# A change to a kernel

A Trainium2 kernel in Tile. Each change is traced through the code before it is run; then its result is given, and at the end why.

## The inputs

From the reference program:

~~~python
D_MODEL = 1024
BATCH = 1
SEQ = 512
DEPTH = 2
DEC_BATCH = 8
DEC_SEQ = 8
PAST_LEN = 4096
PAGE_SIZE = 128
N_AB = (DEPTH + 1) // 2
N_CONV = DEPTH // 2
A_HEADS = 8
A_HEAD_DIM = 64
A_WIDTH = A_HEADS * A_HEAD_DIM
DECAY_LORA = 64
AAA_LORA = 64
GATE_LORA = 128
A_PROJ = 3 * A_WIDTH + DECAY_LORA + AAA_LORA + GATE_LORA
A_SPLITS = (A_WIDTH, 2 * A_WIDTH, 3 * A_WIDTH, 3 * A_WIDTH + DECAY_LORA, 3 * A_WIDTH + DECAY_LORA + AAA_LORA)
A_GN_EPS = 64e-5
B_HEADS = 8
B_HEAD_DIM = 64
B_WIDTH = B_HEADS * B_HEAD_DIM
B_PROJ = 4 * B_WIDTH
RET_CHUNK = 128
ROPE_BASE = 10000.0
B_GN_EPS = 1e-5
CONV_W = 3
D_FF = 4 * D_MODEL
LN_EPS = 1e-5
ALPHA = (2.0 * DEPTH) ** 0.25
BETA = (8.0 * DEPTH) ** -0.25
kernel_name = 'hybrid_rwkv7_retnet_shortconv_step'
_first_inputs = setup_inputs
_narrow_inputs = setup_inputs
~~~

The reference program's inputs, by name, type and shape:

~~~text
x_prompt: float32 [1, 512, 1024]
x_sample: float32 [8, 8, 1024]
state_shift: float32 [1, 8, 1792]
state_wkv: float32 [1, 8, 8, 64, 64]
state_ret: float32 [1, 8, 8, 64, 64]
state_conv: float32 [1, 8, 2, 1024]
w_in_ab: float32 [1, 1024, 3840]
mu_a: float32 [1, 1792]
w0: float32 [1, 512]
w2: float32 [1, 64, 512]
a0: float32 [1, 512]
a2: float32 [1, 64, 512]
g2: float32 [1, 128, 512]
k_k: float32 [1, 512]
k_a: float32 [1, 512]
r_k: float32 [1, 8, 64]
lnx_g: float32 [1, 512]
lnx_b: float32 [1, 512]
gn_g: float32 [1, 512]
gn_b: float32 [1, 512]
w_out_ab: float32 [1, 1024, 1024]
w_in_conv: float32 [1, 1024, 3072]
conv_w: float32 [1, 3, 1024]
w_out_conv: float32 [1, 1024, 1024]
ln1_g: float32 [2, 1024]
ln1_b: float32 [2, 1024]
ln2_g: float32 [2, 1024]
ln2_b: float32 [2, 1024]
w_up: float32 [2, 1024, 4096]
w_down: float32 [2, 4096, 1024]
~~~

## The kernel

This version passes the check below. Parts that the changes do not touch are left out, as marked.

~~~python
import copy
from contextlib import ExitStack
import numpy as np
import concourse.bacc as bacc
import concourse.bass as bass
import concourse.tile as tile
from concourse import mybir
from concourse.bass_utils import run_bass_kernel_spmd
F32 = mybir.dt.float32
F32R = mybir.dt.float32r
AF = mybir.ActivationFunctionType
ALU = mybir.AluOpType
PSUM = bass.MemoryType.PSUM
P = 128
NT = 576
# ... lines 16 to 19 left out
class Trunk:
# ... lines 21 to 59 left out
    def parts(self, hi, lo, src):
        n = src.shape[1]
        c = self.chunk if len(src.shape) == 3 and n > 4 else n
        for i in range(0, n, c):
            s = slice(i, i + c)
            a = self.nc.scalar.copy(hi[:, s], src[:, s])
            b = self.nc.vector.tensor_tensor(out=lo[:, s], in0=src[:, s], in1=hi[:, s].bitcast(F32), op=ALU.subtract)
# ... lines 67 to 72 left out
    def ensure_(self, u, half=False):
        nc = self.nc
        u = min(u, self.nu - 1)
        while self.done <= u:
            if self.done in self.pairs:
# ... lines 78 to 81 left out
                for _ in self.half: pass
# ... lines 83 to 127 left out
    def mm(self, acc, u, k, x, g, first, last):
        s = slice(g * GN, (g + 1) * GN)
# ... lines 130 to 135 left out
    def gemm(self, u0, n, x, evac, head=0, tail=0, after=None, early=False, far=0):
# ... lines 137 to 142 left out
        for i, (js, g) in enumerate(slots):
# ... lines 144 to 152 left out
            accs = [self.p_acc.tile([P, GN], F32, tag="acc", name="acc") for _ in js]
# ... lines 154 to 161 left out
    def gemm7(self, u, x7, evac):
        for _ in self.steps7(u, x7, evac): pass
    def steps7(self, u, x7, evac, begun=False):
# ... lines 165 to 169 left out
        l, r = slice(0, GN), slice(GN, NT)
# ... lines 171 to 177 left out
        V, G = nc.vector, nc.gpsimd
        nc.scalar.copy(s1, product(0))
# ... lines 180 to 184 left out
        nc.scalar.copy(s5, product(3))
        add(V, u3, product(4), ta[:, r])
        add(G, ta[:, r], ta[:, r], s5)
        add(V, ta[:, r], product(5), ta[:, r])
        evac(0, ta)
        add(G, tb[:, r], u3, s5)
# ... lines 191 to 202 left out
    def ln_add(self, st, m, g, r, a, first):
        nc, cf = self.nc, self.cfg[st['n'], g]
        V, G = nc.vector, nc.gpsimd
        st[g, m] = r
        if m == 0:
# ... lines 208 to 214 left out
            nc.scalar.copy(c, ps)
            for x in range(KT):
                t = st['x'][x][:, g * GN:(g + 1) * GN]
                e = G if x in cf['pg'] else V
# ... lines 219 to 224 left out
        self.ln_sum(st, 's', m, g, r, cf['ds'], cf['sv'])
        t = self.p_tmp.tile([P, GN], F32, tag="t", name="lt", bufs=self.tb)
# ... lines 227 to 247 left out
    def ln_finish(self, st, g, par, out, last=False):
# ... lines 249 to 252 left out
        nc.scalar.copy(mn, mean)
# ... lines 254 to 301 left out
def consts():
# ... lines 303 to 308 left out
    d['ident'] = np.eye(128)
# ... lines 310 to 334 left out
    d['cd'] = np.exp(lg[hp] * 128.0)
    d['cds'] = np.exp(lg[hp] * 8.0)
    n1 = ('ident', 'id64', 'ob', 'ob2', 'st_p', 'in_p', 'st_s', 'in_s', 'ob16', 'cu', 'cus', 'bm')
# ... lines 338 to 340 left out
    for names in (n1, n2, [k for k in d if k not in n1 + n2]):
        o, cols = {}, 0
        for k in names:
            o[k] = (cols, d[k].shape[1])
            cols += d[k].shape[1]
# ... lines 346 to 357 left out
SCB = 4
# ... lines 359 to 362 left out
def beside(*gens):
    t, now = [[0.0, i, g] for i, g in enumerate(gens)], 0.0
# ... lines 365 to 373 left out
class Mixers:
# ... lines 375 to 377 left out
        self.bufs = {'hd': 2, 'e': 4, 'kr': 2, 'w6': 1}
# ... lines 379 to 381 left out
    def ld_consts(self):
# ... lines 383 to 385 left out
        self.C = {k: t[:, o:o + w] for k, (o, w) in self.coff[0].items()}
        po, pn = par_off()
        self.par = {k: self.T.par[:, o:o + w] for k, (o, w) in po.items()}
        lw = self.c.tile([P, 3, 512], F32, name='lw')
        nc.gpsimd.dma_start(lw, self.io['lw'])
        self.w2, self.a2, self.g2 = lw[:, 0], lw[:, 1], lw[:, 2]
        self.sho = self.c.tile([P, 14, 9], F32, name='sho')
        nc.gpsimd.dma_start(self.sho[:, :, 1:9], self.io['sh0'])
        self.ha0 = self.c.tile([P, 4], F32, name='ha0')
        self.omm = self.c.tile([P, 14], F32, name='omm')
        self.hka = self.c.tile([P, 4], F32, name='hka')
        self.omka = self.c.tile([P, 4], F32, name='omka')
        V = nc.vector
        V.tensor_scalar(out=self.ha0, in0=self.par['a0'], scalar1=0.5, scalar2=None, op0=ALU.mult)
        V.tensor_scalar(out=self.omm, in0=self.par['mu'], scalar1=-1.0, scalar2=1.0, op0=ALU.mult, op1=ALU.add)
        V.tensor_scalar(out=self.hka, in0=self.par['ka'], scalar1=0.5, scalar2=None, op0=ALU.mult)
        V.tensor_scalar(out=self.omka, in0=self.par['ka'], scalar1=-0.5, scalar2=1.0, op0=ALU.mult, op1=ALU.add)
    def ld_consts2(self):
        nc = self.nc
        cs = [self.e('kr'), self.e('kr')]
        for t, (o, w) in zip(cs, self.coff[1].values()):
            nc.scalar.dma_start(t, self.io['cst2'][:, o:o + w])
        t = self.m.tile([P, 9, 3, 64], F32, tag='b3', name='cst3', bufs=1).rearrange('p a b c -> p (a b c)')
        nc.scalar.dma_start(t[:, 0:self.io['cst3'].shape[1]], self.io['cst3'])
        self.C.update(cos=cs[0], sin=cs[1])
        self.C.update({k: t[:, o:o + w] for k, (o, w) in self.coff[2].items()})
    def new_set(self, pool, i):
        self.ls = pool.tile([P, 9, 3, 64], F32, name=f'la{i}')
        self.la, self.sv = self.ls[:, :, 0:2], self.ls[:, :, 2]
        self.lr = pool.tile([P, 2, 9, 2, 64], F32, name=f'lr{i}')
        self.uv = pool.tile([P, 2, 9, 64], F32, name=f'uv{i}')
        self.y8 = pool.tile([P, 64], F32, name=f'ye{i}')
        self.la8 = pool.tile([P, 2, 64], F32, name=f'lae{i}')
        self.sv8 = pool.tile([P, 2, 64], F32, name=f'sve{i}')
        self.os = pool.tile([P, 64], F32, name=f'os{i}')
    def act(self, *a, **k):
        self.tabled.append(self.nc.scalar.activation(*a, **k))
    def mxt(self):
        return self.mx.tile([P, 512], F32, tag='mx', name='mx')
# ... lines 425 to 435 stand in the diff
        accs = []
        for g in range(2):
            acc = self.acc2.tile([P, GN], F32, tag='acc2', name='acc2')
            for k in range(KT):
                T.mm(acc, u, k, self.xs, g, k == 0, k == KT - 1)
            accs.append(acc)
            yield g, acc
        del T.split[u]
    def shift(self, u, m, dst):
        nc = self.nc
        mu, om = self.par['mu'][:, m:m + 1], self.omm[:, m:m + 1]
        for g, acc in self.proj(u):
            nc.scalar.activation(dst[:, GN * g:GN * (g + 1)], acc, AF.Copy, scale=om)
            if g == 0:
                last = self.m.tile([P, 1], F32, tag='last', name='last', bufs=2)
                nc.scalar.copy(last, acc[:, GN - 1:GN])
                nc.vector.scalar_tensor_tensor(out=dst[:, 1:GN], in0=acc[:, 0:GN - 1], scalar=mu, in1=dst[:, 1:GN], op0=ALU.mult, op1=ALU.add)
                continue
            nc.vector.scalar_tensor_tensor(out=dst[:, GN:GN + 1], in0=last, scalar=mu, in1=dst[:, GN:GN + 1], op0=ALU.mult, op1=ALU.add)
            nc.vector.scalar_tensor_tensor(out=dst[:, GN + 1:512], in0=acc[:, 0:511 - GN], scalar=mu, in1=dst[:, GN + 1:512], op0=ALU.mult, op1=ALU.add)
            a3 = acc[:, 512 - GN:576 - GN].rearrange('p (b t) -> p b t', b=8)
            d3 = dst[:, 512:576].rearrange('p (b t) -> p b t', b=8)
            nc.vector.scalar_tensor_tensor(out=d3[:, :, 1:8], in0=a3[:, :, 0:7], scalar=mu, in1=d3[:, :, 1:8], op0=ALU.mult, op1=ALU.add)
            nc.vector.scalar_tensor_tensor(out=d3[:, :, 0], in0=self.sho[:, m, 1:9], scalar=mu, in1=d3[:, :, 0], op0=ALU.mult, op1=ALU.add)
            nc.scalar.copy(self.sho[:, m], acc[:, 511 - GN::8])
    def lora(self, u):
        nc = self.nc
        self.lt, self.tw, self.gd = self.e('lt'), self.e('tw'), self.e('gd')
        self.shift(u, 12, self.lt)
        nc.gpsimd.memset(self.tw[64:128], 1.0)
        self.act(self.tw[0:64], self.lt[0:64], AF.Tanh)
# ... lines 467 to 470 left out
    def bmm(self, lhsT, rhs, w=NT):
        r = []
        for o in range(0, w, GN):
            n = min(GN, w - o)
            ps = self.mxt()[:, 0:n]
            self.nc.tensor.matmul(ps, lhsT=lhsT, rhs=rhs[:, o:o + n], start=True, stop=True)
            r.append((slice(o, o + n), ps))
        return r
    def rsqrt(self, v):
        V, n = self.nc.vector, v.shape[-1]
        y = self.m.tile([P, n], F32, tag='rsy', name='rsy', bufs=2)
        a = self.m.tile([P, n], F32, tag='rsa', name='rsa', bufs=2)
        V.tensor_scalar(out=y.bitcast(I32), in0=v.bitcast(I32), scalar1=-0.5, scalar2=float(0x5f3759df), op0=ALU.mult, op1=ALU.add)
# ... lines 484 to 505 left out
    def reloadA(self, p):
# ... lines 507 to 509 left out
        vt = self.m.tile([P, 64 + NT], F32, tag='v', name='v', bufs=2)
        self.nc.gpsimd.memset(vt[:, 0:64], 0.0)
        self.nc.sync.dma_start(vt[:, 64:], self.sp[f'vA{p}'])
        return k, r, vt
    def pre(self, p, k, r, vt):
        nc, par, C = self.nc, self.par, self.C
        V, A, G = nc.vector, nc.scalar, nc.gpsimd
        m = self.m
        pc = slice(p, p + 1)
        cols = slice(128 * p, 128 * (p + 1))
        v = vt[:, 64:]
        c9 = lambda t_: t_.rearrange('p (c t) -> p c t', c=9)
        b8 = lambda t_: t_.rearrange('p (b t) -> p b t', b=8)
        Pv = self.e()
        Pi = m.tile([P, 592], F32, tag='pi', name='pi', bufs=1)
        Pp, Ps = Pi[:, 0:520].rearrange('p (c t) -> p c t', t=65), Pi[:, 520:592].rearrange('p (b t) -> p b t', t=9)
        G.memset(Pp[:, :, 0], 1.0)
        G.memset(Ps[:, :, 0], 1.0)
        a = self.e()
        kn = self.e()
        def decay():
            z = self.mxt()
            for j in range(4):
                nc.tensor.matmul(z[:, 128 * j:128 * (j + 1)], lhsT=self.tw[:, 128 * j:128 * (j + 1)], rhs=self.w2[:, cols], start=True, stop=True)
            zs = self.mxt()[0:64, 0:128]
            nc.tensor.matmul(zs, lhsT=self.tw[:, 512:576], rhs=self.w2[:, cols], start=True, stop=True)
            s = self.e('w6', 640)
            self.act(s[:, 0:512], z, AF.Tanh, scale=0.5)
            self.act(s[0:64, 512:640], zs, AF.Tanh, scale=0.5)
            V.tensor_scalar(out=s[:, 0:512], in0=s[:, 0:512], scalar1=1.0, scalar2=None, op0=ALU.add)
            V.tensor_scalar(out=s[0:64, 512:640], in0=s[0:64, 512:640], scalar1=1.0, scalar2=None, op0=ALU.add)
            yield 4
            cm = self.mxt()
            for j in range(4):
                nc.tensor.matmul(cm[:, 128 * j:128 * (j + 1)], lhsT=s[:, 128 * j:128 * (j + 1)], rhs=C['cu'], start=True, stop=True)
            self.act(Pp[:, :, 1:65], cm.rearrange('p (c t) -> p c t', c=8), AF.Exp, scale=-0.5 * EC)
            self.act(Pv[:, 0:512], cm, AF.Exp, scale=0.5 * EC)
            yield 4
            cs = self.mxt()[:, 0:64]
            nc.tensor.matmul(cs, lhsT=s[0:64, 512:640], rhs=C['cus'][0:64], start=True, stop=True)
# ... lines 550 to 556 stand in the diff
            A.activation(kn, k, AF.Square, scale=par['kk'][:, pc])
            ss = m.tile([P, 10], F32, tag='ss', name='ss', bufs=2)
            G.memset(ss, 1.0)
            sp = self.mxt()
            for w in range(5):
                n = 128 if w < 4 else 64
                nc.tensor.matmul(sp[0:n, 2 * w:2 * w + 2], lhsT=kn[:, 128 * w:128 * w + n], rhs=C['ob2'], start=True, stop=True)
            V.tensor_scalar(out=ss[:, 0:8], in0=sp[:, 0:8], scalar1=1e-24, scalar2=None, op0=ALU.max)
            V.tensor_scalar(out=ss[0:64, 8:10], in0=sp[0:64, 8:10], scalar1=1e-24, scalar2=None, op0=ALU.max)
            yield 3
            self.rsqrt(ss)
            yield 3
            rb = self.e('rb', 640)
            G.tensor_copy(rb.rearrange('p (w t) -> p w t', t=64), ss[:, :, None].to_broadcast([P, 10, 64]))
            yield 2
            rp = self.mxt()
            for w in range(4):
                nc.tensor.transpose(rp[:, 128 * w:128 * (w + 1)], rb[:, 128 * w:128 * (w + 1)], C['ident'])
            rq = self.mxt()[:, 0:64]
            nc.tensor.transpose(rq, rb[0:64, 512:640], C['ident'][0:64, 0:64])
            V.scalar_tensor_tensor(out=kn[:, 0:512], in0=k[:, 0:512], scalar=par['kk'][:, pc], in1=rp, op0=ALU.mult, op1=ALU.mult)
            V.scalar_tensor_tensor(out=kn[:, 512:576], in0=k[:, 512:576], scalar=par['kk'][:, pc], in1=rq, op0=ALU.mult, op1=ALU.mult)
            yield 1
        yield from beside(knorm(), decay())
        yield 1, 'b3'
        yield 1, 'set' + str(p % 2)
        b3 = m.tile([P, 9, 3, 64], F32, tag='b3', name='b3', bufs=1)
        la = self.la
        hr = (slice(0, 64), slice(64, 128))
        V.scalar_tensor_tensor(out=la[:, 0:8, 0], in0=Pp[:, :, 0:64], scalar=-1.0, in1=c9(kn)[:, 0:8], op0=ALU.mult, op1=ALU.mult)
        V.scalar_tensor_tensor(out=b8(la[:, 8, 0]), in0=Ps[:, :, 0:8], scalar=-1.0, in1=b8(kn[:, 512:576]), op0=ALU.mult, op1=ALU.mult)
        V.scalar_tensor_tensor(out=kn, in0=a, scalar=1.0, in1=kn, op0=ALU.add, op1=ALU.mult)
        for h in range(2):
            q = hr[h]
            V.scalar_tensor_tensor(out=b3[q, :, 2 * h], in0=c9(kn)[q], scalar=0.5, in1=c9(Pv)[q], op0=ALU.mult, op1=ALU.mult)
        yield 3
        A.activation(a, a, AF.Identity, scale=self.hka[:, pc], bias=self.omka[:, pc])
        G.tensor_tensor(out=k, in0=k, in1=a, op=ALU.mult)
        V.tensor_tensor(out=b3[:, :, 1], in0=c9(k), in1=c9(Pv), op=ALU.mult)
        V.tensor_tensor(out=la[:, 0:8, 1], in0=c9(r)[:, 0:8], in1=Pp[:, :, 1:65], op=ALU.mult)
        V.tensor_tensor(out=b8(la[:, 8, 1]), in0=b8(r[:, 512:576]), in1=Ps[:, :, 1:9], op=ALU.mult)
        yield 3
        pcl = m.tile([P, 16], F32, tag='pcl', name='pcl', bufs=2)
        G.tensor_copy(pcl[:, 0:8], Pp[:, :, 64])
        G.tensor_copy(pcl[:, 8:16], Ps[:, :, 8])
        V.scalar_tensor_tensor(out=k, in0=r, scalar=par['rk'][:, pc], in1=k, op0=ALU.mult, op1=ALU.mult)
        return la, b3, pcl
    def bonus(self, p, k, v):
        y = self.y[p] = self.e(f'y{p % 2}')
        for sl, ps in self.bmm(self.C['ob'], k):
            self.nc.vector.tensor_tensor(out=y[:, sl], in0=ps, in1=v[:, sl], op=ALU.mult)
        yield 3
    def stage(self, p, la, b3, pcl, vt):
        nc, C = self.nc, self.C
        V, A, G = nc.vector, nc.scalar, nc.gpsimd
        m = self.m
        hr = (slice(0, 64), slice(64, 128))
        lp = m.tile([P, 2, 9, 64], F32, tag='lp', name='lp', bufs=2)
        lr, sv, uv = self.lr, self.sv, self.uv
        for cc, st, inn in ((range(0, 4), 'st_p', 'in_p'), (range(4, 8), 'st_p', 'in_p'), (range(8, 9), 'st_s', 'in_s')):
# ... lines 617 to 627 stand in the diff
        for h in range(2):
            q = hr[h]
            G.tensor_tensor(out=b3[q, 0:8, h:h + 2], in0=b3[q, 0:8, h:h + 2],
                            in1=pcl[q, 0:8, None, None].to_broadcast([64, 8, 2, 64]), op=ALU.mult)
            b8 = b3[q, 8, h:h + 2].rearrange('p s (c t) -> p s c t', c=8)
            G.tensor_tensor(out=b8, in0=b8, in1=pcl[q, None, 8:16, None].to_broadcast([64, 2, 8, 8]), op=ALU.mult)
        d1 = self.dr.tile([8, 9, 16, 16], F32, tag='d1', name='d1', bufs=4)
        d2 = self.dr.tile([2, 8, 9, 16, 16], F32, tag='d2', name='d2', bufs=4)
        S = nc.sync
        for hb in range(8):
# ... lines 638 to 652 stand in the diff
            n = 4 if w0 < 7 else 2
            ps = self.mxt().rearrange('p (i t) -> p i t', i=4)
            for i in range(n):
                w = w0 + i
                k = 128 if w < 8 else 64
                nc.tensor.transpose(ps[0:k, i], vt[:, 64 + 64 * w:64 + 64 * w + k], C['ident'])
            lo = max(w0, 0)
            A.copy(uv[0:64, 1, lo:w0 + n], ps[0:64, lo - w0:n, 64:128])
            n0 = min(n, 8 - w0)
            A.copy(uv[64:128, 0, w0 + 1:w0 + 1 + n0], ps[64:128, 0:n0, 0:64])
        for h in range(2):
            o = hr[1 - h]
            G.tensor_copy(self.la8[o, h], lp[o, h, 8])
            G.tensor_copy(self.sv8[o, h], uv[o, h, 8])
        self.done.append(p)
        yield SD[5]
        ps = self.mxt().rearrange('p (c t) -> p c t', c=8)
        for c in range(8):
            for q in hr:
                self.tr(ps[q, c], la[q, c, 0], q)
        px = self.mxt().rearrange('p (c t) -> p c t', c=8)
        for c in range(8):
            for h in range(2):
                o = hr[1 - h]
                nc.tensor.matmul(px[hr[h], c], lhsT=lp[o, h, c], rhs=uv[o, h, c], start=True, stop=True)
        A.copy(la[:, 0:8, 0], ps)
        V.tensor_copy(sv[:, 0:8], px)
        yield 2
        return lp, lr, sv, uv, d1, d2
    def inverse(self, p, lp, d1, d2):
        nc, C = self.nc, self.C
        V, A, G = nc.vector, nc.scalar, nc.gpsimd
        m = self.m
        S = nc.sync
        hr = (slice(0, 64), slice(64, 128))
# ... lines 688 to 691 left out
        X = m.tile([P, 512], F32, tag='tt', name='X', bufs=1)[0:72, 0:256]
        S.dma_start(LX, d1.rearrange('b c s t -> (b c) (s t)'))
# ... lines 694 to 696 left out
        G.tensor_copy(XT.rearrange('p (j t) -> p j t', j=16), X.rearrange('p (t j) -> p j t', j=16))
        for i, (x, t0) in enumerate(((X, self.T0), (XT, self.Y0))):
            S.dma_start(d2[i].rearrange('b c s t -> (b c) (s t)'), x)
            for hb in range(8):
                h, b = divmod(hb, 4)
                S.dma_start(t0[16 * hb:16 * hb + 16, :, h, 16 * b:16 * b + 16], d2[i, hb, 0:8 + i].rearrange('c s t -> s c t'))
        lm = m.tile([P, 512], F32, tag='tt', name='lm', bufs=1).rearrange('p (c t) -> p c t', c=8)
        for h, q in enumerate(hr):
            G.tensor_tensor(out=lm[q], in0=lp[q, h, 0:8], in1=C['ob16'][q, None, :].to_broadcast([64, 8, 64]), op=ALU.mult)
            A.copy(self.lro[q], self.lr[q, h, 0:8])
        yield VT[3]
        bd = lambda x, c: x[:, c].rearrange('p h t -> p (h t)')
        ps = self.mxt().rearrange('p (i t) -> p i t', i=8)
        for c in range(8):
            nc.tensor.matmul(ps[:, c], lhsT=bd(self.T0, c), rhs=lm[:, c], start=True, stop=True)
        for h, q in enumerate(hr):
            A.copy(self.mb[q, :, h], ps[q])
        for h, q in enumerate(hr):
            G.tensor_copy(self.y8[q], self.Y0[q, 8, h])
# ... lines 716 to 718 left out
        for n in range(4):
            for j in range(0, 8, 4):
                ps = self.mxt().rearrange('p (i x t) -> p i x t', i=4, x=2)
                for i in range(4):
                    nc.tensor.matmul(ps[:, i], lhsT=bd(self.mb if n < 3 else self.Y0, j + i), rhs=v[:, j + i], start=True, stop=True)
                cs = slice(j, j + 4)
                if n < 3:
                    V.tensor_tensor(out=self.vv[:, cs], in0=ps, in1=rhs[:, cs], op=ALU.add)
                else:
                    for h, q in enumerate(hr):
                        A.copy(self.mb[q, cs, h], ps[q, :, 0])
                        V.tensor_copy(self.uv[q, h, cs], ps[q, :, 1])
# ... lines 731 to 733 left out
        V, nb = self.nc.vector, 16
# ... lines 735 to 750 left out
    def scan(self, p, pcl, lp):
        nc, C = self.nc, self.C
        V, A, G = nc.vector, nc.scalar, nc.gpsimd
        la, lr, sv, uv = self.la, self.lr, self.sv, self.uv
        hr = (slice(0, 64), slice(64, 128))
        S, m = self.wkvo[:, p], self.m
        f8 = lambda: self.mxt().rearrange('p (c t) -> p c t', c=8)
        G.tensor_tensor(out=la[:, 0:8, 0], in0=C['id64'][:, None, :].to_broadcast([P, 8, 64]), in1=pcl[:, 0:8, None].to_broadcast([P, 8, 64]), op=ALU.mult)
        for j in range(0, 8, 4):
            ps = self.mxt().rearrange('p (c x t) -> p c x t', c=4, x=2)
            for i in range(4):
                nc.tensor.matmul(ps[:, i], lhsT=self.mb[:, j + i].rearrange('p h t -> p (h t)'), rhs=self.lro[:, j + i], start=True, stop=True)
            d = la[:, j:j + 4]
            V.tensor_tensor(out=d, in0=ps, in1=d, op=ALU.add)
        yield -1, 'inv'
        yield SD[1]
        ps = f8()
        for c in range(8):
            for h in range(2):
                nc.tensor.matmul(ps[hr[h], c], lhsT=lr[:, h, c, 0], rhs=uv[:, h, c], start=True, stop=True)
        A.copy(sv[:, 1:8], ps[:, 0:7])
        A.copy(S, ps[:, 7])
        yield SD[2]
        yield 1, 'ch'
        ch = self.pc.tile([P, 512], F32, tag='ch', name='ch', bufs=1).rearrange('p (c t) -> p c t', c=8)
        for c in range(1, 8):
            for q in hr:
                nc.tensor.matmul(ch[q, c], lhsT=la[q, c, 0], rhs=sv[q, c], start=True, stop=True)
            d = sv[:, c + 1] if c < 7 else S
            V.tensor_tensor(out=d, in0=ch[:, c], in1=d, op=ALU.add)
            yield SD[3]
        yield -1, 'ch'
        yield 1, 'po'
# ... lines 784 to 792 stand in the diff
        nc, C = self.nc, self.C
        V, A, G = nc.vector, nc.scalar, nc.gpsimd
        la, lr, uv, ot = self.la, self.lr, self.uv, self.os
        la8, sv8 = self.la8, self.sv8
        m = self.m
        hr = (slice(0, 64), slice(64, 128))
        yield 1, 's0'
        s0 = m.tile([P, 8, 64], F32, tag='s0', name='s0', bufs=1)
        nc.gpsimd.dma_start(s0, self.io['wkv0'][:, p])
        yield 3
        u0 = self.mxt()[:, 0:128].rearrange('p (b x t) -> p b x t', b=8, x=2)
        for b in range(8):
            for h in range(2):
                q = hr[h]
                nc.tensor.matmul(u0[q, b], lhsT=s0[q, b], rhs=la[q, 8, :, 8 * b:8 * b + 8], start=True, stop=True)
        A.copy(ot.rearrange('p (b t) -> p b t', b=8), u0[:, :, 1])
        for h in range(2):
            q = hr[h]
            A.copy(la8[q, h].rearrange('p (b t) -> p b t', b=8), u0[q, :, 0])
            G.tensor_copy(sv8[q, h], C['id64'][q])
        yield 4
        X = self.mxt()[:, 0:64]
        for h in range(2):
            nc.tensor.matmul(X[hr[h]], lhsT=la8[:, h], rhs=sv8[:, h], start=True, stop=True)
        xs = m.tile([P, 64], F32, tag='rot', name='x8', bufs=2)
        A.copy(xs, X)
        U = self.mxt()[:, 0:64]
        for h in range(2):
            nc.tensor.matmul(U[hr[h]], lhsT=self.y8[hr[h]], rhs=xs[hr[h]], start=True, stop=True)
        A.copy(uv[hr[0], 0, 8], U[hr[0]])
        V.tensor_copy(uv[hr[1], 1, 8], U[hr[1]])
        yield 4
        O = self.mxt()[:, 0:64]
        for h in range(2):
            nc.tensor.matmul(O[hr[h]], lhsT=uv[:, h, 8], rhs=lr[:, h, 8, 1], start=True, stop=True)
        V.tensor_tensor(out=ot, in0=O, in1=ot, op=ALU.add)
# ... lines 829 to 839 stand in the diff
        nc.sync.dma_start(self.outs['swkv'][:, p], s0)
        yield -1, 's0'
        yield 4
    def hnorm(self, po, oT, eps, gam, bet, lock):
        nc, C = self.nc, self.C
        V, A, G = nc.vector, nc.scalar, nc.gpsimd
        m = self.m
        dt = self.e('hd', 640)
        d = dt.rearrange('p (w h t) -> p w h t', w=5, h=2)
        d3 = dt.rearrange('p (w t) -> p w t', w=10)
        sm = m.tile([P, 10], F32, tag='hs', name='hs', bufs=3)
        pb = self.mxt()[0:64, 0:128].rearrange('p (h t) -> p h t', h=2)
        nc.tensor.transpose(pb.rearrange('p h t -> p (h t)'), oT, C['ident'])
        G.memset(sm, 0.0)
        G.memset(d[64:128, 4], 0.0)
        p8 = po.rearrange('p w h t -> p (w h) t')
        V.tensor_reduce(out=sm[:, 0:8], in_=p8, axis=AX.X, op=ALU.add)
        V.tensor_reduce(out=sm[0:64, 8:10], in_=pb, axis=AX.X, op=ALU.add)
        V.tensor_scalar(out=sm, in0=sm, scalar1=1.0 / 64, scalar2=None, op0=ALU.mult)
        V.tensor_tensor(out=d3[:, 0:8], in0=p8, in1=sm[:, 0:8, None].to_broadcast([P, 8, 64]), op=ALU.subtract)
        V.tensor_tensor(out=d[0:64, 4], in0=pb, in1=sm[0:64, 8:10, None].to_broadcast([64, 2, 64]), op=ALU.subtract)
        yield HD[0]
        A.activation(p8, d3[:, 0:8], AF.Square)
        A.activation(pb, d[0:64, 4], AF.Square)
        vr = m.tile([P, 10], F32, tag='hs', name='hv', bufs=3)
        G.memset(vr, 0.0)
        V.tensor_reduce(out=vr[:, 0:8], in_=p8, axis=AX.X, op=ALU.add)
        V.tensor_reduce(out=vr[0:64, 8:10], in_=pb, axis=AX.X, op=ALU.add)
        V.tensor_scalar(out=vr, in0=vr, scalar1=1.0 / 64, scalar2=eps, op0=ALU.mult, op1=ALU.add)
        for l in lock: yield -1, l
        yield HD[1]
        self.rsqrt(vr)
        yield HD[2]
        V.tensor_tensor(out=d3, in0=d3, in1=vr[:, :, None].to_broadcast([P, 10, 64]), op=ALU.mult)
        yield 1
        ps = self.mxt()
        for w in range(4):
            nc.tensor.transpose(ps[:, 128 * w:128 * (w + 1)], d[:, w].rearrange('p h t -> p (h t)'), C['ident'])
        pb = self.mxt()[:, 0:64]
        nc.tensor.transpose(pb, d[0:64, 4].rearrange('p h t -> p (h t)'), C['ident'][0:64, 0:64])
# ... lines 880 to 882 left out
    def ya(self, p, po):
        nc, par, C = self.nc, self.par, self.C
        V, A, G = nc.vector, nc.scalar, nc.gpsimd
        m = self.m
        pc = slice(p, p + 1)
        hr = (slice(0, 64), slice(64, 128))
# ... lines 889 to 891 left out
        pb = self.mxt()[:, 0:64]
        for q in hr:
            self.tr(pb[q], self.os[q], q)
        V.tensor_reduce(out=sm[:, 0:8], in_=po, axis=AX.X, op=ALU.add)
        V.tensor_reduce(out=sm[:, 8:9], in_=pb, axis=AX.X, op=ALU.add)
        V.tensor_scalar(out=sm, in0=sm, scalar1=1.0 / 64, scalar2=None, op0=ALU.mult)
        V.tensor_tensor(out=d[:, 0:8], in0=po, in1=sm[:, 0:8, None].to_broadcast([P, 8, 64]), op=ALU.subtract)
        V.tensor_scalar(out=d[:, 8], in0=pb, scalar1=sm[:, 8:9], scalar2=None, op0=ALU.subtract)
        yield HD[0]
        A.activation(po, d[:, 0:8], AF.Square)
        A.activation(pb, d[:, 8], AF.Square)
        vr = m.tile([P, 10], F32, tag='hs', name='hv', bufs=3)[:, 0:9]
        V.tensor_reduce(out=vr[:, 0:8], in_=po, axis=AX.X, op=ALU.add)
        V.tensor_reduce(out=vr[:, 8:9], in_=pb, axis=AX.X, op=ALU.add)
        V.tensor_scalar(out=vr, in0=vr, scalar1=1.0 / 64, scalar2=A_EPS, op0=ALU.mult, op1=ALU.add)
        yield -1, 'po'
# ... lines 908 to 911 left out
        V.tensor_tensor(out=d, in0=d, in1=vr[:, :, None].to_broadcast([P, 9, 64]), op=ALU.mult)
        yield 1
        ps = self.mxt()
        for c in range(8):
            for q in hr:
                self.tr(ps[q, 64 * c:64 * c + 64], d[q, c], q)
        pb = self.mxt()[:, 0:64]
        for q in hr:
# ... lines 920 to 924 left out
        V.tensor_tensor(out=y, in0=dt, in1=y, op=ALU.add)
        for sl, ps in self.bmm(self.g2[:, 128 * p:128 * (p + 1)], self.gd):
            V.tensor_tensor(out=y[:, sl], in0=ps, in1=y[:, sl], op=ALU.mult)
# ... lines 928 to 930 left out
    def spill(self, u, name):
        t = self.e('stg')
        for g, acc in self.proj(u):
            self.nc.scalar.copy(t[:, GN * g:GN * (g + 1)], acc)
# ... lines 935 to 937 left out
    def ret_front(self, p):
        nc, C = self.nc, self.C
        V, A, G = nc.vector, nc.scalar, nc.gpsimd
# ... lines 941 to 945 left out
        vt = self.m.tile([P, 640], F32, tag='v', name='rvt', bufs=2)
        kt = self.e(('rb', 'w6')[p % 2], 640)
        if p < 2: self.y[4 + p] = self.e(('lt', 'tw')[p])
        g = self.y[4 + p]
        nc.sync.dma_start(g, self.sp[f'g{p}'])
        for nm, t in (('q', vt), ('k', kt)):
# ... lines 952 to 954 left out
        for x, t in zip(xs, (vt, kt)):
            V.tensor_tensor(out=t[:, 0:NT], in0=t[:, 0:NT], in1=C['sin'], op=ALU.mult)
            G.tensor_tensor(out=x, in0=x, in1=C['cos'], op=ALU.mult)
            V.tensor_tensor(out=x, in0=x, in1=t[:, 0:NT], op=ALU.add)
            yield 2
        self.act(vt[:, 0:NT], g, AF.Tanh, scale=0.5)
        v = kt[:, 0:NT]
        nc.sync.dma_start(v, self.sp[f'v{p}'])
        V.scalar_tensor_tensor(out=g, in0=vt[:, 0:NT], scalar=1.0, in1=g, op0=ALU.add, op1=ALU.mult)
        vt = vt.rearrange('p (c t) -> p c t', c=5)
        for x, nm in zip(xs, ('qd', 'kd')):
            c = C[nm][:, 128 * p:128 * (p + 1)]
            x4 = x[:, 0:512].rearrange('p (c t) -> p c t', c=4)
            G.tensor_tensor(out=x4, in0=x4, in1=c[:, None, :].to_broadcast([P, 4, 128]), op=ALU.mult)
            x8 = x[:, 512:576].rearrange('p (c t) -> p c t', c=8)
            G.tensor_tensor(out=x8, in0=x8, in1=c[:, None, 0:8].to_broadcast([P, 8, 8]), op=ALU.mult)
        yield 3
        kt = kt.rearrange('p (c t) -> p c t', c=5)
        lg = log_gamma()
        for src, dst, kd in ((v, vt, 0), (xs[1], kt, 1)):
            ps = self.mxt().rearrange('p (c t) -> p c t', c=4)
            for c in range(4):
                nc.tensor.transpose(ps[:, c], src[:, 128 * c:128 * (c + 1)], C['ident'])
            pq = self.mxt()[0:64, 0:128]
            nc.tensor.transpose(pq, src[:, 512:576], C['ident'])
            if kd:
                for h in range(2):
                    g = lg[2 * p + h]
                    A.activation(dst[:, 0:4, 64 * h:64 * h + 64], ps[:, :, 64 * h:64 * h + 64], AF.Copy, scale=float(np.exp(128 * g)))
                    A.activation(dst[0:64, 4, 64 * h:64 * h + 64], pq[:, 64 * h:64 * h + 64], AF.Copy, scale=float(np.exp(8 * g)))
            else:
                A.copy(dst[:, 0:4], ps)
                A.copy(dst[0:64, 4], pq)
            yield 2
        return xs + [vt, kt]
    def ret_back(self, p, q, k, vt, kt):
        nc, C, par = self.nc, self.C, self.par
        V, A, G = nc.vector, nc.scalar, nc.gpsimd
        m = self.m
# ... lines 994 to 1007 stand in the diff
            yield 2
        lk = ('ch', 'po')[p % 2]
        yield 1, lk
# ... lines 1011 to 1032 stand in the diff
                ps = self.mxt()[0:64, 0:64]
                nc.tensor.matmul(ps, lhsT=k[hr[h], 512:576], rhs=q[hr[h], 512:576], start=True, stop=True)
# ... lines 1035 to 1042 stand in the diff
            for h in range(2):
                nc.tensor.matmul(ps[hr[h]], lhsT=vt[0:64, 4, 64 * h:64 * h + 64], rhs=ss[:, h], start=True, stop=True)
            V.tensor_tensor(out=ot, in0=ot, in1=ps, op=ALU.add)
            yield 3
# ... lines 1047 to 1057 stand in the diff
        yield from beside(scan(), sample(), state())
        dn = yield from self.hnorm(po, ot, B_EPS, par['gng'][:, p:p + 1], par['gnb'][:, p:p + 1], (lk,))
        y = self.y[4 + p]
        V.scalar_tensor_tensor(out=y, in0=y, scalar=0.5, in1=dn, op0=ALU.mult, op1=ALU.mult)
        self.done.append(f'ret{p}')
def set_na(a, b):
    global SEQ, PROJ
    B = [('B', p, j) for p in range(4) for j in range(4)]
    s = lambda p: [('S', p, j) for j in range(3)]
    SEQ = [('A', 0, j) for j in range(3)] + s(1) + B[:a] + s(2) + B[a:a + b] + s(3) + B[a + b:]
    PROJ = [{'B': (14, 18, 22, 26)}.get(k, (4, 0, 8, 0))[j] + p for k, p, j in SEQ]
set_na(4, 1)
def wtile(w):
    K, M = w.shape
    return w.reshape(K // 1024, 8, 128, M // 128, 128).transpose(0, 3, 2, 1, 4).reshape(-1, 128, 1024)
def col(v):
    return v.reshape(-1, 128).T
def prep(inp):
    c = np.ascontiguousarray
    X = np.concatenate([inp['x_prompt'].reshape(512, 1024), inp['x_sample'].reshape(64, 1024)])
    d = {}
    d['x'] = X.T.reshape(8, 128, 576).transpose(1, 0, 2)
    t = wtile(inp['w_in_ab'][0])
    order = [12, 13]
    order += PROJ
    ws = [t[order], wtile(inp['w_out_ab'][0])]
    def mlp(l):
        up = wtile(inp['w_up'][l]); dn = wtile(inp['w_down'][l]).reshape(4, 8, 128, 1024)
        for q in range(4): ws.extend([up[8*q:8*q+8], dn[q]])
    mlp(0)
    t = wtile(inp['w_in_conv'][0])
# ... lines 1089 to 1097 left out
    lw[1, 64:] = inp['a2'][0]
# ... lines 1099 to 1152 left out
def drive(tc, *gens):
# ... lines 1154 to 1157 left out
    tc.cur_priority = base + max(p for _, p in SCHEDULE) + 10000
CFG = {(n, g): dict(ds=() if n else tuple(range(8)), dq=() if n else tuple(range(8)), sv=(7,), qv=(7,), pg=(1, 2, 3, 4, 5, 6, 7), mulv=(0, 3, 6), affv=()) for n in range(4) for g in range(2)}
# ... lines 1160 to 1168 left out
class Wout:
# ... lines 1170 to 1173 left out
    def weights(self, m, k0, n, keep=False):
# ... lines 1175 to 1177 left out
        self.nc.scalar.copy(hi, t)
# ... lines 1179 to 1182 left out
    def part(self, ks, first):
        nc, T = self.nc, self.T
        h = {}
        for i, k in enumerate(ks):
# ... lines 1187 to 1191 left out
            nc.scalar.copy(h[k][0], y)
            nc.gpsimd.tensor_tensor(out=h[k][1], in0=y, in1=h[k][0].bitcast(F32), op=ALU.subtract)
            yield 1
        for m in range(8):
            accs = [self.acc.tile([P, GN], F32, tag='wa', name='wa') for _ in range(2)]
            for j in range(0, len(ks), 2):
                n = min(2, len(ks) - j)
                hi, lo = self.weights(m, ks[j], n)
                for g, a in enumerate(accs):
                    for x in range(n):
                        T.mm3(a, hi[:, P * x:P * (x + 1)], lo[:, P * x:P * (x + 1)], *[c[:, GN * g:GN * (g + 1)] for c in h[ks[j + x]]], j + x == 0, j + x == len(ks) - 1)
            for g, a in enumerate(accs):
# ... lines 1204 to 1211 left out
def build(tc, i, o, coff):
    nc = tc.nc
    T = Trunk(tc, i['w'], ahead=2)
    with ExitStack() as es:
# ... lines 1216 to 1223 left out
        with ExitStack() as s1:
            M = Mixers(T, i, o, coff)
# ... lines 1226 to 1252 left out
            M1 = copy.copy(M)
            M1.new_set(sets, 1)
            T.ensure(0)
            for k in range(KT):
                t = (M, M1)[k // 4].lr.rearrange('p a b c d -> p (a b c d)')[:, NT * (k % 4):NT * (k % 4 + 1)]
                (nc.gpsimd if k % 2 else nc.scalar).dma_start(t, i['x'][:, k])
                nc.scalar.copy(M.xs[k][0], t)
# ... lines 1260 to 1262 left out
            MB = copy.copy(M)
            for n in ('ls', 'la', 'lr', 'sv', 'uv', 'y8', 'la8', 'sv8', 'os'):
                setattr(MB, n, getattr(M1, n))
            R = copy.copy(M)
            R.reto = R.m.tile([P, 4, 64], F32, name='reto', bufs=1)
            B0, B1 = copy.copy(M), copy.copy(MB)
            B0.mx = B1.mx = mxb
            se = ExitStack()
            def projs():
                for n, (kind, p, j) in enumerate(SEQ):
                    if kind == 'A':
                        M.proj_A(p, j, 2 + n)
                    elif kind == 'S':
# ... lines 1276 to 1291 left out
            def pres():
                for p in range(4):
                    X = (M, MB)[p % 2]
                    yield lambda: p < 2 or p - 2 in M.done
                    if p < 1:
                        yield lambda: len(M.ready) > p
                        k, r, vt = M.ready[p]
                    else:
                        yield lambda: f'A2{p}' in M.sp
                        k, r, vt = M.reloadA(p)
                    pr[p] = (yield from X.pre(p, k, r, vt)) + (vt,)
                    if p > 1: yield lambda: f'ya{p - 2}' in M.done
                    yield from X.bonus(p, k, vt[:, 64:])
                    M.done.append(f'bonus{p}')
            def stages():
                for p in range(4):
                    yield lambda: p in pr
                    la, b3, pcl, vt = pr[p]
                    st[p] = (pcl, (yield from (M, MB)[p % 2].stage(p, la, b3, pcl, vt)))
            pr = {}
            def back(p):
                X = (B0, B1)[p % 2]
                yield lambda: p in st
                pcl, (lp, lr, sv, uv, d1, d2) = st[p]
                yield from X.inverse(p, lp, d1, d2)
                M.done.append(f'inv{p}')
                po = yield from X.scan(p, pcl, lp)
                yield lambda: f'sam{p}' in M.done
                yield lambda: f'bonus{p}' in M.done
                yield from X.ya(p, po)
# ... lines 1322 to 1336 left out
            def wout():
                for n, (ks, ns) in enumerate(WP):
# ... lines 1339 to 1346 left out
            RF = copy.copy(R)
# ... lines 1348 to 1350 left out
            nc.sync.dma_start(o['pret'], R.reto)
            ss.close()
            se.close()
        with ExitStack() as s2:
# ... lines 1355 to 1375 left out
            nc.scalar.copy(T.hs[7][0], W.y[7])
# ... lines 1377 to 1383 left out
def trunk(T, es, par, i, o, w7, opened):
# ... lines 1385 to 1387 left out
    po, _ = par_off()
    const = es.enter_context(tc.tile_pool(name='cc', bufs=1))
    sc = const.tile([P, 8, 8, 2], F32, name='sc'); nc.gpsimd.dma_start(sc, i['sconv'])
    so = const.tile([P, 8, 9, 2], F32, name='so')
    cw = par[:, po['cw'][0]:po['cw'][0] + 24].rearrange('p (j m) -> p j m', j=3)
    gs = [slice(0, GN), slice(GN, NT)]
    b3 = lambda a: a.rearrange('p (b t) -> p b t', b=8)
    tmp = lambda n: pt.tile([P, GN], F32, tag='t', name=n, bufs=T.tb)
    cut = lambda pair, s: (pair[0][:, s], pair[1][:, s])
    def lnpar(n):
        b = par[:, po['ln'][0] + 16 * n:po['ln'][0] + 16 * n + 16]
        return b[:, 0:8], b[:, 8:16]
    def split(dst, src):
        T.parts(*dst, src)
# ... lines 1402 to 1406 left out
    def sums():
        for k in range(4):
            ts = [T.wide('ts').rearrange('p (a b) -> p a b', a=2) for _ in range(2)]
            t = lambda n: ts[n // 2][:, n % 2]
            (el, er), (ol, or_) = [[x[2 * k + j][:, s] for s in gs] for j in range(2)]
            for n, (a, b) in enumerate(((er, el), (or_, t(0)), (or_, er), (ol, t(1)))):
# ... lines 1413 to 1455 left out
    for g in range(2):
        for m, (hi, lo) in enumerate(w7):
# ... lines 1458 to 1473 left out
    def padded(k):
        u = T.wide('ue', 594)
        nc.gpsimd.memset(u[:, 0:2], 0.0)
        nc.gpsimd.tensor_copy(b3(u[:, 514:594])[:, :, 0:2], sc[:, k])
        return u
    def keep(u, k):
        nc.gpsimd.tensor_copy(so[:, k, 0], u[:, 512:514])
        nc.gpsimd.tensor_copy(so[:, k, 1:9], b3(u[:, 514:594])[:, :, 8:10])
    mul = lambda e, o, p, q: e.tensor_tensor(out=o, in0=p, in1=q, op=ALU.mult)
    def evac_in(j, g, a):
        i_, w = divmod(j, 3)
        V = nc.vector
        if w == 0:
            t = tmp('cg'); nc.scalar.copy(t, a); cgt[g] = t
        elif w == 1:
# ... lines 1489 to 1491 left out
            else:
                u = ue[i_]
                mul(V, u[:, 290:514], a[:, 0:224], cgt[1][:, 0:224])
                mul(V, b3(u[:, 514:594])[:, :, 2:10], b3(a[:, 224:288]), b3(cgt[1][:, 224:288]))
# ... lines 1496 to 1500 left out
        else:
# ... lines 1502 to 1505 left out
            else:
                mul(V, t[:, 0:224], a[:, 0:224], c[:, 288:512])
                mul(V, b3(t[:, 224:288]), b3(a[:, 224:288]), b3(c[:, 512:592])[:, :, 2:10])
            split(cut(hs[i_], gs[g]), t)
    def evac_in7(k0, w):
        def f(j, t):
# ... lines 1512 to 1515 left out
            elif w == 1:
                u = padded(k)
                mul(nc.gpsimd, u[:, 2:514], t[:, 0:512], cgt[j][:, 0:512])
                mul(nc.gpsimd, b3(u[:, 514:594])[:, :, 2:10], b3(t[:, 512:576]), b3(cgt[j][:, 512:576]))
# ... lines 1520 to 1522 left out
            else:
                c = cv[j]
                mul(V, t[:, 0:512], t[:, 0:512], c[:, 0:512])
                mul(V, b3(t[:, 512:576]), b3(t[:, 512:576]), b3(c[:, 512:592])[:, :, 2:10])
# ... lines 1527 to 1544 left out
~~~

## The check

Each version is built for the chip and then run in the instruction-level simulator with its race detector on. The run must end, and the outputs must be finite and agree with the reference within bounds. A version can fail by a data race, a semaphore race, a deadlock, NaN or inf, wrong values, a read of memory that it has not written, or a refusal by the build. The simulator fills memory that was never written with NaN and refuses most reads of bytes that still belong to an earlier tile. Tile gives a tile its slot at its first write; tiles of one tag take their slots in the order in which the code first writes them, while other ready work may be reordered; a deadlock over slots is found when the kernel is built.

## Change 1, to the kernel above

~~~diff
--- before.py
+++ after.py
@@ -425,11 +425,7 @@
     def e(self, tag='e', w=NT):
         return self.m.tile([P, w], F32, tag=tag, name=tag, bufs=self.bufs.get(tag, 1))
     def tr(self, out, src, q):
-        i = self.C['ident'][q, q]
-        if q.start:
-            self.nc.tensor.matmul(out, lhsT=src, rhs=i, start=True, stop=True)
-        else:
-            self.nc.tensor.transpose(out, src, i)
+        self.nc.tensor.matmul(out, lhsT=src, rhs=self.C['ident'][q, q], start=True, stop=True)
     def proj(self, u):
         T = self.T
         T.ensure(min(u + T.ahead, 29))
@@ -550,7 +546,7 @@
             self.act(Ps[:, :, 1:9], cs.rearrange('p (b t) -> p b t', b=8), AF.Exp, scale=-0.5 * EC)
             self.act(Pv[:, 512:576], cs, AF.Exp, scale=0.5 * EC)
             yield 2
-            for sl, ps in self.bmm(self.a2[64:128, cols], self.lt[64:128]):
+            for sl, ps in self.bmm(self.a2[:, cols], self.lt):
                 self.act(a[:, sl], ps, AF.Tanh, scale=0.5, bias=self.ha0[:, pc])
             yield 2
         def knorm():
@@ -617,11 +613,11 @@
             n = len(cc)
             cs = slice(cc[0], cc[0] + n)
             bc = lambda mk: mk[:, None, :].to_broadcast([P, n, 64])
-            for h in range(2):
-                q, o = hr[h], hr[1 - h]
-                ps = self.mxt()[:, 0:128 * n].rearrange('p (i x t) -> p i x t', i=n, x=2)
-                for i, c in enumerate(cc):
-                    nc.tensor.matmul(ps[:, i], lhsT=b3[q, c, h:h + 2].rearrange('p s t -> p (s t)'), rhs=la[q, c], start=True, stop=True)
+            both = [self.mxt()[:, 0:128 * n].rearrange('p (i x t) -> p i x t', i=n, x=2) for _ in range(2)]
+            for i, c in enumerate(cc):
+                for h, q in enumerate(hr):
+                    nc.tensor.matmul(both[h][:, i], lhsT=b3[q, c, h:h + 2].rearrange('p s t -> p (s t)'), rhs=la[q, c], start=True, stop=True)
+            for h, ps in enumerate(both):
                 V.tensor_tensor(out=lp[:, h, cs], in0=ps[:, :, 0], in1=bc(C[st]), op=ALU.mult)
                 V.tensor_tensor(out=lr[:, h, cs, 1], in0=ps[:, :, 1], in1=bc(C[inn]), op=ALU.mult)
             yield VT[0]
@@ -638,15 +634,15 @@
             b = hb % 4
             S.dma_start(d1[hb].rearrange('c s t -> s c t'), lp[16 * hb:16 * hb + 16, hb // 4, :, 16 * b:16 * b + 16])
         yield 1
-        for h in range(2):
-            q = hr[h]
-            ps = self.mxt().rearrange('p (i t) -> p i t', i=8)
-            for c in range(8):
-                nc.tensor.transpose(ps[:, c], b3[q, c, h:h + 2].rearrange('p s t -> p (s t)'), C['ident'][q, q])
-            A.copy(lr[:, h, 0:8, 0], ps)
-            ps = self.mxt()[:, 0:64]
-            nc.tensor.transpose(ps, b3[q, 8, h:h + 2].rearrange('p s t -> p (s t)'), C['ident'][q, q])
-            A.copy(lr[:, h, 8, 0], ps)
+        both = [self.mxt().rearrange('p (i t) -> p i t', i=8) for _ in range(2)]
+        for c in range(8):
+            for h, q in enumerate(hr):
+                nc.tensor.transpose(both[h][:, c], b3[q, c, h:h + 2].rearrange('p s t -> p (s t)'), C['ident'][q, q])
+        for h in range(2): A.copy(lr[:, h, 0:8, 0], both[h])
+        both = [self.mxt()[:, 0:64] for _ in range(2)]
+        for h, q in enumerate(hr):
+            nc.tensor.transpose(both[h], b3[q, 8, h:h + 2].rearrange('p s t -> p (s t)'), C['ident'][q, q])
+        for h in range(2): A.copy(lr[:, h, 8, 0], both[h])
         yield -1, 'b3'
         yield 2
         for w0 in (-1, 3, 7):
@@ -784,9 +780,10 @@
         po = self.pc.tile([P, 512], F32, tag='po', name='po', bufs=1).rearrange('p (c t) -> p c t', c=8)
         for c in range(8):
             for h, q in enumerate(hr):
-                nc.tensor.matmul(po[q, c], lhsT=lr[:, h, c, 1], rhs=uv[:, h, c], start=True, stop=c == 0)
-                if c:
-                    nc.tensor.matmul(po[q, c], lhsT=la[q, c, 1], rhs=sv[q, c], start=False, stop=True)
+                nc.tensor.matmul(po[q, c], lhsT=lr[:, h, c, 1], rhs=uv[:, h, c], start=c == 0, stop=True, skip_group_check=c > 0)
+        for c in range(1, 8):
+            for q in hr:
+                nc.tensor.matmul(po[q, c], lhsT=la[q, c, 1], rhs=sv[q, c], start=False, stop=True, skip_group_check=True)
         yield SD[4]
         return po
     def sample(self, p, pcl):
@@ -829,11 +826,12 @@
         self.done.append(f'sam{p}')
         yield 1
         sp = self.mxt().rearrange('p (b t) -> p b t', b=8)
-        for h in range(2):
-            km = m.tile([P, 512], F32, tag='sc', name='km', bufs=SCB).rearrange('p (c t) -> p c t', c=8)
+        kms = [m.tile([P, 512], F32, tag='sc', name='km', bufs=SCB).rearrange('p (c t) -> p c t', c=8) for _ in range(2)]
+        for h, km in enumerate(kms):
             G.tensor_tensor(out=km, in0=lr[:, h, 8, 0][:, None, :].to_broadcast([P, 8, 64]),
                             in1=C['bm'][:, :, None].to_broadcast([P, 8, 64]), op=ALU.mult)
-            for b in range(8):
+        for b in range(8):
+            for h, km in enumerate(kms):
                 nc.tensor.matmul(sp[hr[h], b], lhsT=km[:, b], rhs=uv[:, h, 8], start=True, stop=True)
         G.tensor_tensor(out=s0, in0=s0, in1=pcl[:, 8:16, None].to_broadcast([P, 8, 64]), op=ALU.mult)
         V.tensor_tensor(out=s0, in0=s0, in1=sp, op=ALU.add)
@@ -994,14 +992,15 @@
         hr = (slice(0, 64), slice(64, 128))
         s0 = m.tile([P, 592], F32, tag='pi', name='rs0', bufs=1)[:, 0:512].rearrange('p (b t) -> p b t', b=8)
         nc.sync.dma_start(s0, self.io['ret0'][:, p])
-        S = m.tile([P, 2, 64], F32, tag='rS', name='rS', bufs=2)
+        S = m.tile([P, 2, 2, 64], F32, tag='rS', name='rS', bufs=1)
         G.memset(S, 0.0)
         scs = []
-        for h in range(2):
-            ps = self.mxt().rearrange('p (c t) -> p c t', c=4)
-            for c in range(4):
-                cs = slice(128 * c, 128 * (c + 1))
+        both = [self.mxt().rearrange('p (c t) -> p c t', c=4) for _ in range(2)]
+        for c in range(4):
+            cs = slice(128 * c, 128 * (c + 1))
+            for h, ps in enumerate(both):
                 nc.tensor.matmul(ps[:, c], lhsT=k[hr[h], cs], rhs=q[hr[h], cs], start=True, stop=True)
+        for ps in both:
             sc = m.tile([P, 512], F32, tag='sc', name='sc', bufs=SCB).rearrange('p (c t) -> p c t', c=4)
             V.tensor_tensor(out=sc, in0=ps, in1=C['cz'][:, None, :].to_broadcast([P, 4, 128]), op=ALU.mult)
             scs.append(sc)
@@ -1011,22 +1010,25 @@
         po = self.pc.tile([P, 512], F32, tag=lk, name='rpo', bufs=1).rearrange('p (c h t) -> p c h t', c=4, h=2)
         ot = m.tile([P, 64], F32, tag='rot', name='rot', bufs=2)
         def scan():
+            ps = self.mxt()[:, 0:256].rearrange('p (c t) -> p c t', c=4)
             for c in range(4):
-                cs = slice(128 * c, 128 * (c + 1))
-                if c:
-                    nc.tensor.matmul(po[:, c].rearrange('p h t -> p (h t)'), lhsT=q[:, cs], rhs=S.rearrange('p h t -> p (h t)'), start=True, stop=False)
                 for h in range(2):
-                    nc.tensor.matmul(po[:, c, h], lhsT=scs[h][:, c], rhs=vt[:, c, 64 * h:64 * h + 64], start=(c == 0), stop=(c == 0 or h == 1))
-                ps = self.mxt()[:, 0:64]
-                for h in range(2):
-                    nc.tensor.matmul(ps[hr[h]], lhsT=kt[:, c, 64 * h:64 * h + 64], rhs=vt[:, c, 64 * h:64 * h + 64], start=True, stop=True)
-                for h in range(2):
-                    q_, d = hr[h], (S[hr[h], h] if c < 3 else self.reto[hr[h], p])
+                    nc.tensor.matmul(ps[hr[h], c], lhsT=kt[:, c, 64 * h:64 * h + 64], rhs=vt[:, c, 64 * h:64 * h + 64], start=True, stop=True)
+            for c in range(4):
+                for h, q_ in enumerate(hr):
+                    d = S[q_, c % 2, h] if c < 3 else self.reto[q_, p]
                     if c == 0:
-                        A.copy(d, ps[q_])
+                        A.copy(d, ps[q_, c])
                     else:
-                        V.scalar_tensor_tensor(out=d, in0=S[q_, h], scalar=C['cd'][q_, p:p + 1], in1=ps[q_], op0=ALU.mult, op1=ALU.add)
-                yield 2
+                        V.scalar_tensor_tensor(out=d, in0=S[q_, (c - 1) % 2, h], scalar=C['cd'][q_, p:p + 1], in1=ps[q_, c], op0=ALU.mult, op1=ALU.add)
+                if c == 1:
+                    yield 2
+                    for x in range(4):
+                        for h in range(2):
+                            nc.tensor.matmul(po[:, x, h], lhsT=scs[h][:, x], rhs=vt[:, x, 64 * h:64 * h + 64], start=x + h == 0, stop=True, skip_group_check=x + h > 0)
+                if 0 < c:
+                    nc.tensor.matmul(po[:, c].rearrange('p h t -> p (h t)'), lhsT=q[:, 128 * c:128 * (c + 1)], rhs=S[:, (c - 1) % 2].rearrange('p h t -> p (h t)'), start=False, stop=True, skip_group_check=True)
+                    yield 2
         def sample():
             ss = m.tile([64, 2, 64], F32, tag='rss', name='rss', bufs=1)
             for h in range(2):
@@ -1035,8 +1037,8 @@
                 V.tensor_tensor(out=ss[:, h], in0=ps, in1=C['in_s'][0:64], op=ALU.mult)
             yield 1
             ps = self.mxt()[:, 0:64]
-            for h in range(2):
-                for b in range(8):
+            for b in range(8):
+                for h in range(2):
                     nc.tensor.matmul(ps[hr[h], 8 * b:8 * b + 8], lhsT=s0[hr[h], b], rhs=q[hr[h], 512 + 8 * b:520 + 8 * b], start=True, stop=True)
             A.copy(ot, ps)
             ps = self.mxt()[:, 0:64]
@@ -1047,11 +1049,12 @@
         def state():
             yield RS
             sp = self.mxt().rearrange('p (b t) -> p b t', b=8)
-            for h in range(2):
-                km = m.tile([P, 512], F32, tag='sc', name='rkm', bufs=SCB).rearrange('p (c t) -> p c t', c=8)
+            kms = [m.tile([P, 512], F32, tag='sc', name='rkm', bufs=SCB).rearrange('p (c t) -> p c t', c=8) for _ in range(2)]
+            for h, km in enumerate(kms):
                 G.tensor_tensor(out=km[0:64], in0=kt[0:64, 4, None, 64 * h:64 * h + 64].to_broadcast([64, 8, 64]),
                                 in1=C['bm'][0:64, :, None].to_broadcast([64, 8, 64]), op=ALU.mult)
-                for b in range(8):
+            for b in range(8):
+                for h, km in enumerate(kms):
                     nc.tensor.matmul(sp[hr[h], b], lhsT=km[0:64, b], rhs=vt[0:64, 4, 64 * h:64 * h + 64], start=True, stop=True)
             V.scalar_tensor_tensor(out=s0, in0=s0, scalar=C['cds'][:, p:p + 1], in1=sp, op0=ALU.mult, op1=ALU.add)
             nc.sync.dma_start(self.outs['sret'][:, p], s0)
~~~

### Trace

1. The hunks.
- `tr`: both halves use a matmul against `ident[q, q]`.
- `decay`: the `a2` product contracts over 128 partitions instead of 64:128.
- `stage`, scores: two `mx` tiles live, h innermost.
- `stage`, transposes of `b3`: two `mx` tiles live, twice.
- `scan`: flags and order of the `po` matmuls (one bank, tag `po`).
- `sample`: two `sc` tiles live, matmuls into `sp` interleaved.
- `ret_back` head: `S` becomes `[P, 2, 2, 64]`, `bufs=1`; two `mx` tiles live.
- `ret_back.scan`: one `ps` of 256 columns; `S` ping-pong; `po` flags.
- `ret_back.sample`: loop swap.
- `ret_back.state`: two `sc` tiles live.

2. `tr`. For `q` = 0:64 the matmul gives `src.T @ I`, the transpose; lhsT and rhs both start at partition 0, K = 64, fp32. The 64:128 half writes partitions 64 to 127, other quadrants of the bank. Each output is written once with `start=True`, so no accumulation depends on the bits.

3. `self.bmm(self.a2[:, cols], self.lt)`. Are rows 0:64 zero and finite? `shift(u, 12, self.lt)` writes all 128 partitions, so `lt` is written and finite. `lw` is loaded whole by `dma_start(lw, self.io['lw'])`. The printed `lw[1, 64:] = inp['a2'][0]` fills rows 64:128 only. The line creating `lw` is left out. The printed `w2` product contracts over 128 rows with `tw[64:128]` set to 1.0, so something was placed in `lw[0, 64:]` on purpose; it does not show `lw[1, :64]`. No printed line writes those rows with non-zero values.

4. `stage` scores. For `cc` = range(0, 4): `both[0]` and `both[1]` are 512 fp32 columns, one bank each. Trip c = 0 writes `both[0][:, 0]` from row tile 0:64 and `both[1][:, 0]` from row tile 64:128. The Trainium skill page "PSUM — Partial Sum Buffer" warns that two row tiles writing one bank and quadrant collide; here the two tiles are live together and hold separate banks. For `cc` = range(8, 9), n = 1, 128 columns each. The second loop does not use `q`. The transposes follow the same layout: `both[h][:, c]` is `[128, 64]`, copied to `lr[:, h, 0:8, 0]` after all eight writes.

5. Do two live `mx` tiles deadlock? The readers of `both[0]` now come after the first write of `both[1]`. `ret_front` writes `ps` then `pq` before `A.copy(dst[:, 0:4], ps)`, but that copy could free a slot first; there, only PE order matters. Now the later matmuls into `both[0]` are traced after the first into `both[1]`, though no data edge ties them. In `stage` no `yield` lies between allocation and the readers, so no other generator interposes. The pool sizes of `mx` and `mxb` are left out; two slots suffice. In `ret_back` head the `yield 2` sits between the readers of `both[0]` and `both[1]`; `both[1]` is already written and its reader needs only an `sc` slot.

6. `scan`, `po`. Loop one: c = 0, h = 0 has `start=True`, partitions 0:64, clearing bits of the bank on quadrants 0 and 1; h = 1 clears quadrants 2 and 3. The same skill page states that a matmul without the first flag overwrites where the bit is clear and adds where it is set. So c = 1 to 7 overwrite columns 64c to 64c+63 and set the bits. Loop two adds `la[q, c, 1].T @ sv[q, c]` for c = 1 to 7 onto set bits. Does the order hold? The Trainium skill page "TensorE: Matmul & The Clock Gate" states matmuls start and end in program order. That c = 0 is issued before c = 1 rests on Tile: `po` is one tile in one bank, and two TensorE instructions on one bank of a tile get queue order in the order traced, though the columns are disjoint. Loop two writes the same bytes as loop one, which gives a dependency. Row tiles 0:64 and 64:128 write disjoint quadrants.

7. `sample` and `state`: `sc` count with `SCB = 4`. In `ret_back`, `scs` holds 2 until the `po` matmuls, and `kms` takes 2: total 4. The A-side `sample` may ask for 2 more at the same time. First writes follow code order. Each `kms` pair is written and read with no `yield` between, so its release needs only the `sp` slot. If `scs` are live and an A-side pair is traced, that is 4; a `state` pair traced later waits for the A-side pair's matmuls, traced earlier. No cycle forms from the printed lines. The `scs` are now released earlier, at c = 1.

8. `ret_back.scan`, values. `G.memset(S, 0.0)` covers all 256 columns. c = 0: `S[q, 0, h] = ps[q, 0]`. c = 1: `S[q, 1, h] = cd·S[q, 0, h] + ps[q, 1]`; then the eight `po` matmuls; then `po[:, 1] += q.T @ S[:, 0]`, state after chunk 0, as before. c = 2: writes `S[q, 0, h]` from `S[q, 1, h]`, after the traced read of `S[:, 0]`, so Tile adds the write-after-read wait; `po[:, 2]` reads `S[:, 1]`. c = 3: `reto` from `S[q, 0, h]`; `po[:, 3]` reads `S[:, 0]`, state after chunk 2. Off-diagonal blocks stay zero. `S[:, j]` merges to 128 contiguous columns.

9. `rpo` bits. x = 0, h = 0 has M = 128, clearing all four quadrants of the bank; the other seven overwrite their 64 columns; the `S` matmuls add over 128 columns, all set. The bank belongs to tag `lk` alone, so no other `start=True` intervenes. `scs[0]` is produced before `scs[1]` on VectorE, so the starting matmul is ready no later than the rest.

10. `ps` in `ret_back.scan` now lives across the yields at c = 1 and c = 2, while `sample` and `state` take `mx` tiles. Its readers depend on `S` and the `po` matmuls. Those need the `lk` slot and `scs`, not another `mx` slot, and the others release their tiles without `scan`. With two or more slots the printed order shows no cycle. `A.copy(d, ps[q_, 0])` and the VectorE reads share a bank; Tile serializes engines on one tensor's bank, and c = 1 also depends on `S[:, 0]`. The stt has one PSUM input, legal.

11. Space. `rS` was 2 × 512 B, is 1 × 1024 B: unchanged. With `bufs=1` the next `memset(S)` waits for the previous `ret_back`'s readers, which are traced earlier if the backs run in turn; those lines are left out.

12. `ret_back.sample` swap: outputs `ps[hr[h], 8b:8b+8]` are single `start=True` writes, heads in disjoint quadrants.

13. Weighing. No fault follows from the printed lines. Open points: rows 0:64 of `lw[1]`, the `mx` pool depth, and the builder's acceptance of `skip_group_check`. The riskiest new access is the `start=False` overwrite into `po`, closed by `start=c == 0` on each half and `start=x + h == 0`. A slot deadlock ranks next as possible only. The forecast is a pass.

Verdict before the run: it passes the check (chance of passing: 70 in 100).

### Result

The version passed the check. It also gave the right result on a Trainium2 chip.

## Why change 1 passed

A near version failed with a data race:

~~~text
PsumBankConflict: PSUM bank conflict (core 0): PE WRITE(rpo_4320) and the earlier PE WRITE(rpo_4320) both use PSUM bank 0, partitions 0-31, and nothing orders them: the earlier instruction is PE instruction #2436 and engine PE is only synchronized with PE instructions through #2414. PSUM collision: two Tensor Engine matmuls from different row tiles (stationary operands at SBUF partitions 0 and 64, tiling mode 64x128) write the same PSUM bank quadrant (partitions 0-127 and 0-127) without ordering. The PE array runs different row tiles of one tiling mode concurrently; on trn2 this is NRT error 1004 (PSUM_COLLISION) at 4 or more fp32 columns per matmul and silently wrong sums at 1-2 columns.
[cut]
~~~

From that version to this one:

~~~diff
--- before.py
+++ after.py
@@ -781,5 +781,5 @@
         for c in range(8):
             for h, q in enumerate(hr):
-                nc.tensor.matmul(po[q, c], lhsT=lr[:, h, c, 1], rhs=uv[:, h, c], start=True, stop=True)
+                nc.tensor.matmul(po[q, c], lhsT=lr[:, h, c, 1], rhs=uv[:, h, c], start=c == 0, stop=True, skip_group_check=c > 0)
         for c in range(1, 8):
             for q in hr:
@@ -991,9 +991,8 @@
         m = self.m
         hr = (slice(0, 64), slice(64, 128))
-        t = m.tile([P, 592], F32, tag='pi', name='rs0', bufs=1)
-        s0, S2 = t[:, 0:512].rearrange('p (b t) -> p b t', b=8), t[:, 512:576]
+        s0 = m.tile([P, 592], F32, tag='pi', name='rs0', bufs=1)[:, 0:512].rearrange('p (b t) -> p b t', b=8)
         nc.sync.dma_start(s0, self.io['ret0'][:, p])
-        S = m.tile([P, 2, 64], F32, tag='rS', name='rS', bufs=2)
-        S = [S[:, 0], S[:, 1], S2, self.reto[:, p]]
+        S = m.tile([P, 2, 2, 64], F32, tag='rS', name='rS', bufs=1)
+        G.memset(S, 0.0)
         scs = []
         both = [self.mxt().rearrange('p (c t) -> p c t', c=4) for _ in range(2)]
@@ -1017,18 +1016,18 @@
                     nc.tensor.matmul(ps[hr[h], c], lhsT=kt[:, c, 64 * h:64 * h + 64], rhs=vt[:, c, 64 * h:64 * h + 64], start=True, stop=True)
             for c in range(4):
-                if c == 0:
-                    A.copy(S[c], ps[:, c])
-                else:
-                    V.scalar_tensor_tensor(out=S[c], in0=S[c - 1], scalar=C['cd'][:, p:p + 1], in1=ps[:, c], op0=ALU.mult, op1=ALU.add)
-            yield 2
-            for c in range(4):
-                for h in range(2):
-                    nc.tensor.matmul(po[:, c, h], lhsT=scs[h][:, c], rhs=vt[:, c, 64 * h:64 * h + 64], start=True, stop=True)
-            yield 2
-            for c in range(1, 4):
                 for h, q_ in enumerate(hr):
-                    nc.tensor.matmul(po[:, c, h], lhsT=q[q_, 128 * c:128 * (c + 1)], rhs=S[c - 1][q_], start=False, stop=True, skip_group_check=True)
-            yield 2
-            yield 2
+                    d = S[q_, c % 2, h] if c < 3 else self.reto[q_, p]
+                    if c == 0:
+                        A.copy(d, ps[q_, c])
+                    else:
+                        V.scalar_tensor_tensor(out=d, in0=S[q_, (c - 1) % 2, h], scalar=C['cd'][q_, p:p + 1], in1=ps[q_, c], op0=ALU.mult, op1=ALU.add)
+                if c == 1:
+                    yield 2
+                    for x in range(4):
+                        for h in range(2):
+                            nc.tensor.matmul(po[:, x, h], lhsT=scs[h][:, x], rhs=vt[:, x, 64 * h:64 * h + 64], start=x + h == 0, stop=True, skip_group_check=x + h > 0)
+                if 0 < c:
+                    nc.tensor.matmul(po[:, c].rearrange('p h t -> p (h t)'), lhsT=q[:, 128 * c:128 * (c + 1)], rhs=S[:, (c - 1) % 2].rearrange('p h t -> p (h t)'), start=False, stop=True, skip_group_check=True)
+                    yield 2
         def sample():
             ss = m.tile([64, 2, 64], F32, tag='rss', name='rss', bufs=1)
~~~

The weakest place is the `rpo` bank in `ret_back.scan`, where the change splits the old per-chunk groups apart. The near version added the state term per head: `lhsT=q[q_, 128 * c:128 * (c + 1)]`, `rhs=S[c - 1][q_]`, output `po[:, c, h]`. Its two stationary operands start at partitions 0 and 64, and both outputs cover partitions 0-127 of one bank. The message describes that pair: `rpo_4320`, tiling mode 64x128.

The rule comes from the message and agrees with the Trainium skill page "PSUM — Partial Sum Buffer": different row tiles of one tiling mode run concurrently and must not write one bank and quadrant unordered. Disjoint columns do not help.

This version keeps what protected the original kernel. `G.memset(S, 0.0)` leaves `S` block-diagonal, so one matmul with `lhsT=q[:, 128 * c:128 * (c + 1)]` contracts over all 128 partitions and serves both heads. No `rpo` matmul uses a row tile.

The near version also had `start=True` on every first-pass `po` matmul. By that page each one clears the bank's bits, so the later `start=False` adds would overwrite every block that they add to but the last one written in each quadrant. The run stopped at the race, before any output was compared, so this follows from the page and is not shown by the run. `start=c == 0` and `start=x + h == 0` close it.

The trace in hindsight. Steps 8 and 9 decided it: the zeroed off-diagonal blocks of `S`, the merged 128-column operand and the single starting matmul. The trace applied the row-tile rule in steps 4, 6 and 12 but never to `rpo`; it checked bits and values there and ranked the flags as the riskiest access.

Steps 3, 5, 10 and 11 rested on left-out lines (`lw`, pool depth, order of the backs). Step 6 took it from Tile's queue order within one bank of a tile that the starting matmul is issued first, and the same order covers `rpo` in step 9. The passes in the simulator and on the chip settle these for this build: rows 0:64 of `lw[1]` do no harm, the `mx` and `sc` slots suffice, and `skip_group_check` is accepted.

To carry over. When matmuls are split or interleaved per 64-partition half, check each pair of one tiling mode whose stationary operands start at partitions 0 and 64 and that nothing orders: their outputs need different PSUM banks or different quadrants, not merely different columns. When accumulation groups in one bank are regrouped into passes, check that only the first matmul per bank and quadrant carries `start=True`.
